# A change to a kernel

A Trainium2 kernel in raw Bass. Each change is traced through the code before it is run; then its result is given, and at the end why.

## The inputs

From the reference program:

~~~python
D_MODEL = 1024
BATCH = 1
SEQ = 1024
DEPTH = 1
HEAD_DIM = 64
A_HEADS = 8
B_HEADS = 8
IDX_HEADS = 8
IDX_DIM = 64
DILATED_PATTERNS = ((128, 1), (512, 4), (2048, 16))
TOPK_MAX = 256
D_A = A_HEADS * HEAD_DIM
D_B = B_HEADS * HEAD_DIM
D_FF = ((8 * D_MODEL + 767) // 768) * 256
ROPE_THETA = 10000.0
RMS_EPS = 1e-6
BLOCK = 128
ATTN_SCALE = HEAD_DIM ** -0.5
IDX_SCALE = (IDX_DIM ** -0.5) * (IDX_HEADS ** -0.5)
IN_SPLITS = (D_A, D_A, D_A, D_B, HEAD_DIM, HEAD_DIM, IDX_HEADS * IDX_DIM, IDX_DIM, IDX_HEADS, D_MODEL, D_MODEL)
IN_OFFSETS = tuple(int(o) for o in np.cumsum(IN_SPLITS)[:-1])
D_IN = int(sum(IN_SPLITS))
MLA_HEADS = 4
MLA_NOPE = 128
MLA_ROPE = 64
MLA_V = 128
Q_LORA = D_MODEL // 4
KV_LORA = D_MODEL // 8
MLA_QK = MLA_NOPE + MLA_ROPE
MLA_WIDTH = MLA_HEADS * MLA_V
DIFF_HEADS = 4
DIFF_D = 64
DIFF_V = 2 * DIFF_D
DIFF_QK_WIDTH = DIFF_HEADS * 2 * DIFF_D
DIFF_WIDTH = DIFF_HEADS * DIFF_V
MIX_WIDTH = MLA_WIDTH + DIFF_WIDTH
D_FF_2 = 4 * D_MODEL
def setup_inputs(seed=0):
    out = dict(first_inputs(seed))
    for name, value in second_inputs(seed + 1).items():
        if name != "x":
            out[name + "_2"] = value
    return out
def setup_inputs(seed=0):
    import zlib
    import numpy as np
    out = dict(_drawn_inputs(seed))
    spreads = {}
    factors = {'norm_mix': 4.861,
     'norm_ffn': 2.951,
     'attn_norm_w_2': 2.816,
     'q_a_norm_w_2': 8.0,
     'kv_a_norm_w_2': 8.0,
     'mla_q_norm_w_2': 8.0,
     'mla_k_norm_w_2': 8.0,
     'diff_q_norm_w_2': 5.674,
     'diff_k_norm_w_2': 6.226,
     'diff_out_norm_w_2': 41.178,
     'mlp_norm_w_2': 9.195}
    for name, (base, spread) in spreads.items():
        noise = np.random.default_rng([zlib.crc32(name.encode()), seed]).standard_normal(out[name].shape)
        drawn = base * np.exp(spread * noise) if base else spread * noise
        out[name] = __import__('jax').numpy.asarray(drawn.astype(out[name].dtype))
    for name, factor in factors.items():
        out[name] = (out[name] * factor).astype(out[name].dtype)
    return out
~~~

## The kernel

This version passes the check below. Parts that the changes do not touch are left out, as marked.

~~~python
from contextlib import ExitStack
import math
import numpy as np
import concourse.bass as bass
from concourse import mybir
F32 = mybir.dt.float32
F32R = mybir.dt.float32r
I32 = mybir.dt.int32
ACT = mybir.ActivationFunctionType
ALU = mybir.AluOpType
AX = mybir.AxisListType
P = 128
T = 1024
D = 1024
QT = T // P
DC = D // P
HALF = 512
CH = P * DC
# ... lines 19 to 58 left out
        self.sem, self.known, self.count = sem, known, 0
    def mark(self, *key, by=1):
        self.count += by
        self.known[key] = self.count
        return self.sem, by
    def at(self, *key):
        return self.sem, self.known.get(key, 1) if self.known is not None else 1
# ... lines 66 to 75 left out
def _emit(nc, ctx, known, a):
    base0 = (nc.sbuf_base + 63) // 64 * 64
    def at(name, offset, shape, dt=F32):
        return nc.alloc_sbuf_tensor_at(name, shape, dt, offset=base0 + offset)
    K = 1024
    G1, G2, WB, M0, X0, R0 = 0, 64 * K, 128 * K, 152 * K, 152 * K + 7424, 184 * K + 7424
    g1h, g1l = at("g1_hi", G1, [P, DC, T], F32R), at("g1_lo", G1 + 32 * K, [P, DC, T], F32R)
    g2h, g2l = at("g2_hi", G2, [P, DC, T], F32R), at("g2_lo", G2 + 32 * K, [P, DC, T], F32R)
    w_raw = [at(f"w_raw{s}", WB + 4 * K * s, [P, CH]) for s in range(2)]
    w_hi = [at(f"w_hi{s}", WB + 8 * K + 4 * K * s, [P, CH], F32R) for s in range(2)]
    w_lo = [at(f"w_lo{s}", WB + 16 * K + 4 * K * s, [P, CH], F32R) for s in range(2)]
    r_rep = at("r_rep", M0, [P, T])
# ... lines 88 to 102 left out
    xres = at("x_res", X0, [P, DC, T])
# ... lines 104 to 133 left out
    ta, tb = at("t_a", R0, [P, T]), at("t_b", R0 + 4 * K, [P, T])
    NB = {"x": X0, "r": R0, "y": X0 + 16 * K}
    nb = {k: {"sq": [at(f"sq_{k}{s}", o + 4 * K * s, [P, T]) for s in range(2)],
# ... lines 137 to 156 left out
    mqr = [at(f"mqr{p}", G1 + o * K, [P, T]) for p, o in enumerate((32, 56))]
    krz, qrt, qrl = (at(n, G1 + 40 * K, [P, T], dt) for n, dt in (("kr_z", F32), ("q_rope", F32), ("q_rope_lo", F32R)))
    sqn = at("sqn", G1 + 48 * K, [P, T])
    ssq = at("ss_q", G1 + 56 * K, [P, T])
    mrt, sskv = at("mrt", G1 + 52 * K, [P, T]), at("ss_kv", G1 + 52 * K, [P, T])
# ... lines 162 to 168 left out
    yst = [at(f"yst{s}", R0 + 4 * K * s, [P, QT, P]) for s in range(2)]
    B11, T1, B21, B22, T2, T4, T3 = range(7)
    A11, S1, A12, S4, S2, A22, S3 = range(7)
    B_AT = {B11: G2, T1: G2 + 8 * K, B21: G2 + 16 * K, T2: G2 + 24 * K, B22: G1, T4: G1 + 8 * K, T3: G1 + 16 * K}
# ... lines 173 to 179 stand in the diff
        return [[at(f"a_{n}{p}{q}", o[q] + d * K, [P, HALF], dt) for q in range(7)]
                for n, d, dt in (("hi", 0, F32R), ("lo", 2, F32R), ("raw", 2, F32))]
    a_ops = [a_slots(p) for p in range(2)]
    s2t = at("s2_raw", R0 + 12 * K, [P, HALF])
    READ_AT = {2: 1, 4: 2, 3: 3, 6: 5, 5: 7}
    big = [ctx.enter_context(nc.psum_tensor(f"big{s}", [P, T], F32)) for s in range(2)]
    tbank = [ctx.enter_context(nc.psum_tensor(f"tbank{s}", [P, HALF], F32)) for s in range(2)]
    obank = [ctx.enter_context(nc.psum_tensor(f"obank{s}", [P, HALF], F32)) for s in range(2)]
# ... lines 188 to 193 left out
    a_spill = dram("a_spill", [4 * DC, P, T])
    def sig(name):
        return Signal(ctx.enter_context(nc.semaphore(name)), known.setdefault(name, {}))
    w_in_dma = [sig(f"w_loaded{s}") for s in range(2)]
    s_whi, s_wlo = sig("w_hi_done"), sig("w_lo_done")
    s_big = sig("big_done")
    s_rel = sig("big_released")
# ... lines 201 to 228 left out
    s_yh, s_yl = sig("y_hi"), sig("y_lo")
    s_mm, s_msq = sig("max_prepared"), sig("head_squares")
    s_hn = sig("head_normed")
# ... lines 232 to 238 stand in the diff
    s_fn, s_si, s_xlo = sig("act_formed"), sig("silu_done"), sig("act_lo")
    s_asp = [sig(f"act_spilled{n}") for n in range(2)]
    s_rl = [sig(f"act_loaded{n}") for n in range(DC)]
    s_xres, s_fin = sig("x_reloaded"), sig("lambda_ready")
    w_in, w_in2 = a["w_in"][0], a["w_in_2"][0]
    def cols(w, c0, n=P, k0=0, kn=None):
        kn = w.shape[0] if kn is None else kn
        return w[k0:k0 + kn, c0:c0 + n].rearrange("(k p) m -> p k m", p=P)
    def raw(s, k, m, o=0):
        return w_raw[s][:, o:o + k * m].rearrange("p (k m) -> p k m", k=k)
    pieces = {}
    def std(name, w, c0, k0=0, kn=None):
        kn_ = w.shape[0] if kn is None else kn
        pieces[name] = lambda s: [(raw(s, kn_ // P, P), cols(w, c0, P, k0, kn_))]
    def mixed(name, w, parts):
        pieces[name] = lambda s: [(raw(s, DC, P)[:, :, m0:m0 + n], cols(w, c0, n)) for m0, c0, n in parts]
# ... lines 255 to 278 left out
    OUT_OF = {"mlp1": "out", "mlp2": "out2"}
# ... lines 280 to 308 left out
    add = lambda *x: S.append(x)
# ... lines 310 to 383 left out
    def attend(units, filler, late, before=None):
# ... lines 385 to 429 left out
        for part in range(2):
# ... lines 431 to 454 left out
    for tiles, after in zip(batches[1:], ranks[1:]):
# ... lines 456 to 541 left out
        if stage in ("rope", "lin"):
            return x[0]
        if stage in ("kiwi", "kbvb", "uqr"):
# ... lines 545 to 549 left out
        if stage in ("up", "mh", "out"):
# ... lines 551 to 556 left out
        elif stage in ("mlp1", "mlp2"):
# ... lines 558 to 567 left out
    def last_outs(stage):
        return [W["out%s%d" % ("" if stage == "mlp1" else "2_", j)] for j in (DC - 2, DC - 1)]
# ... lines 570 to 573 left out
    def block_source(q, raw0, raw1):
        return {A11: raw0[:, 0:HALF], A12: raw0[:, HALF:T], A22: raw1[:, HALF:T], S2: s2t[:, :]}.get(q)
    def slot_free(stage, q, n):
        if n:
            return s_st.sem, s_st.base(stage) + 7 * (n - 1) + q + 1
        w = last_outs(stage)
        return s_big.at("w", w[0]) if q < 2 else (s_big.at("w", w[1]) if q < 4 else s_big.at("ss", "ffn" if stage == "mlp1" else "mlp2"))
# ... lines 581 to 617 left out
    def score_key(s, ti, part=-1):
# ... lines 619 to 621 left out
    def tgroups(st):
        last = st["tiles"][1] if st["causal"] else QT - 1
# ... lines 624 to 649 left out
    def nb_of(key):
        if key in ("q_a", "kv_a"):
            return nb["y"]
        if key == "attn2":
            return nb["f"]
        return nb["x" if key == "mix" else "r"]
# ... lines 656 to 659 left out
    def head_norm(which, h):
        n, m = nb["y" if h else "f"], 0 if which == "dq" else 1
        return n["sq"][m], n["rt"] if h else nb["f"]["ss"]
    def ss_of(key):
# ... lines 664 to 670 stand in the diff
    def load_bias(sp, h):
        sp.wait_ge(*s_brep.at(3))
        rows = b_spill[h][127:127 + P * (2 * T - 1)].rearrange("(p m) -> p m", p=P)
        sp.dma_start(dbias[h % 2][:, :], rows[:, 0:SPAN]).then_inc(*s_bl[h % 2].mark(h, by=16))
# ... lines 675 to 682 left out
    def _(pe):
        tn, on, pn = [0], [0], [0]
        holder, used, turn = [None, None], [0, 0], [0]
        job = {}
        def finished(b):
            turn[0] += 1
            used[b] = turn[0]
        def take(key, by):
            b = 1 - job["bank"] if job and job["bank"] is not None else (0 if used[0] <= used[1] else 1)
            if holder[b] is not None:
                last, reader = holder[b]
                pe.wait_ge(*reader.at(*last))
# ... lines 695 to 725 left out
        def weight_job(name, key, m, terms, by=s_rel, end=True):
# ... lines 727 to 739 left out
        def full_product(key, by, terms, ready=None):
# ... lines 741 to 771 left out
        for stage, *x in S:
# ... lines 773 to 823 left out
            elif stage == "v_t":
                name, = x
                src = vf if name[0] == "v" else (dvf if name[0] == "d" else mvf)
# ... lines 827 to 874 left out
            elif stage == "pv":
                s, part = x
# ... lines 877 to 880 left out
                groups = tgroups(st)
# ... lines 882 to 940 left out
            elif stage in BLOCKED:
                one = stage == "mlp1"
                out_stage, key, NJ = OUT_OF[stage], "ffn" if one else "mlp2", n_jobs(stage)
                ah, al, _ = a_ops[last_outs(stage)[1] % 2]
                st0 = s_st.loop(stage, total=7 * NJ)
                al0, ar0, dr0 = s_al.base(stage), s_ar.base(stage), s_dr.base(stage)
                p0 = 0 if used[0] <= used[1] else 1
                banks = [tbank[0][:, :], tbank[1][:, :], obank[0][:, :], obank[1][:, :], big[p0][:, 0:HALF], big[p0][:, HALF:T], big[1 - p0][:, 0:HALF]]
                def block_product(q, at_job):
                    pe.wait_ge(s_al.sem, at_job(7, al0 + q + 1))
# ... lines 951 to 957 left out
                for q in range(7):
# ... lines 959 to 961 left out
                    if q == 6:
                        last, reader = holder[1 - p0]
                        pe.wait_ge(*reader.at(*last))
                    block_product(q, lambda m, c: c)
                    if q == 0:
                        sum_of_squares(key)
                        assert pair[("ss", key)] == p0
                with pe.Fori(1, NJ, 1) as i:
                    for q in range(7):
                        if q < 2:
                            pe.wait_ge(s_ar.sem, i * 2 + (ar0 + q - 1))
# ... lines 973 to 980 stand in the diff
                    b1 = s_big.loop(stage, "down", gi, total=DC)
                    r1 = s_rel.base(stage, "down", gi)
                    with pe.Fori(0, DC // 2, 1) as i:
                        for u in range(2):
# ... lines 985 to 992 stand in the diff
                        s_big.known[("w", w1 + n)] = b1 + n + 1
                        s_big.known[(stage, "down", gi, n)] = b1 + n + 1
                for n in range(DC):
                    s_big.known[(stage, n)] = b1 + n + 1
# ... lines 997 to 1002 stand in the diff
                groups = groups1 if one else groups2
                pe.wait_ge(*s_nl.at("ffn" if one else "mlp2", DC - 1))
                for key, by in holder:
                    pe.wait_ge(*by.at(*key))
                p0 = 0 if used[0] <= used[1] else 1
                for gi, (f0, fn) in enumerate(groups):
                    w0 = W[f"gate{f0}" if one else f"up2_{f0}"]
                    n_up = 2 * fn if one else fn
                    last = gi == len(groups) - 1
                    b0 = s_big.loop(stage, "up", gi, total=n_up)
                    r0 = s_rel.base(stage, "up", gi)
                    with pe.Fori(0, n_up // 2, 1) as i:
                        for u in range(2):
                            pe.wait_ge(s_wlo.sem, i * 2 + (w0 + u + 1))
                            pe.wait_ge(s_rel.sem, i * 2 + (r0 + u - 1))
                            passes(big[(p0 + u) % 2], P, (w0 + u) % 2, chunk_terms(g2h, g2l)).then_inc(s_big.sem, 1)
# ... lines 1019 to 1025 left out
                    with pe.Fori(0, n_down // 2, 1) as i:
                        for u in range(2):
# ... lines 1028 to 1030 left out
                            passes(big[(p0 + u) % 2], P, (w1 + u) % 2, chunk_terms(g1h, g1l, fn, ready=ready)).then_inc(s_big.sem, 1)
# ... lines 1032 to 1073 left out
    def _(act):
        tn, pn, rn = [0], [0], [0]
        pt_log = []
        def split(w):
# ... lines 1078 to 1082 left out
            act.activation(w_hi[w % 2][:, :], w_raw[w % 2][:, :], ACT.Copy).then_inc(*s_whi.mark(w))
        def norm(key, j, xj, ready, gain, dest, free=(), scale=1.0):
# ... lines 1085 to 1089 left out
            last = key in ("ffn", "mlp2") and j == DC - 1
            for part in ("square", "hi") if last else ("hi", "square"):
                if part == "hi" and dest is not None:
                    act.activation(dest, xj, ACT.Copy, scale=gains[:, g:g + 1]).then_inc(*s_nh.mark(key, j))
                if part == "square":
                    if j >= 2:
                        act.wait_ge(*s_ss.at(key, j - 2))
# ... lines 1097 to 1106 stand in the diff
            act.activation(ah[q][:, :], az[q][:, :] if src is None else src, ACT.Copy).then_inc(*s_ah.mark(stage, q, n))
        def read_bank(key, dest, width, free=()):
            act.wait_ge(*s_tb.at(*key))
            for f in free:
                act.wait_ge(*f)
            src = tbank[tn[0] % 2][:, 0:width]
            if len(dest.shape) == 3:
                src = src.rearrange("p (i m) -> p i m", i=dest.shape[1])
            act.activation(dest, src, ACT.Copy).then_inc(*s_te.mark(*key))
            tn[0] += 1
        def root(key, mean, dest, free=(), final=None):
            final = dest if final is None else final
# ... lines 1119 to 1126 left out
            act.activation(final, dest, ACT.Exp, scale=-0.5).then_inc(*s_r.mark(*key))
# ... lines 1128 to 1153 left out
        for stage, *x in S:
# ... lines 1155 to 1236 left out
            elif stage == "pv":
                s, part = x
# ... lines 1239 to 1263 left out
            elif stage == "up":
# ... lines 1265 to 1269 left out
                act.activation(g1h[:, j, :], ta[:, :], ACT.Copy).then_inc(*s_mgh.mark("m", j))
            elif stage in blocked_outs:
# ... lines 1272 to 1275 left out
                def square():
                    if j >= 2:
                        act.wait_ge(*s_ss.at(key, j - 2))
                    act.activation(nb_of(key)["sq"][j % 2][:, :], xres[:, j, :], ACT.Square).then_inc(*s_sq.mark(key, j))
# ... lines 1280 to 1311 left out
            elif stage in BLOCKED:
                one = stage == "mlp1"
                out_stage, NJ = OUT_OF[stage], n_jobs(stage)
                if one:
                    act.preload_act_table(ACT.Silu)
                groups = groups1 if one else groups2
                st0 = s_st.base(stage)
                s_ar.loop(stage, total=0)
                w1 = first_down(stage)
                def read(m, q, dest, scale=1.0):
                    act.wait_ge(s_st.sem, st0 + 7 * m + q + 1)
                    act.activation(dest, tbank[q][:, :], ACT.Copy, scale=scale).then_inc(*s_ar.mark(stage, m, q))
                def act_hi(gi, k):
                    gh, gl = down_buffers(stage, gi)
                    f = (groups[gi][0] + k)
# ... lines 1327 to 1340 stand in the diff
                        for q in (S2, A22):
                            weight_hi(stage, q, 0)
                        act.wait_ge(*s_bf.at(out_stage, T3))
# ... lines 1344 to 1350 stand in the diff
                        split(w1)
                        for k in range(2):
                            act_hi(0, k)
# ... lines 1354 to 1357 left out
                    if ahead:
                        for q in (S4, S2):
                            weight_hi(stage, q, m + 1)
                    else:
                        for k in range(4, 6):
                            act_hi(0, k)
                    if ahead:
# ... lines 1365 to 1371 stand in the diff
                    act_hi(0, k)
                for gi in range(len(groups)):
                    for j in range(DC):
                        if gi or j:
                            split(w1 + DC * gi + j + 1)
                        if gi + 1 < len(groups) and j < groups[gi + 1][1]:
                            act_hi(gi + 1, j)
                        if gi == len(groups) - 1 and one:
                            norm("final", j, xres[:, j, :], s_rel.at("mlp1", j), "final", None)
                            g = GAINS["final"][0] + j
                            norm("attn2", j, xres[:, j, :], s_rel.at("mlp1", j), "both", g2h[:, j, :],
                                 scale=gains[:, g:g + 1])
            elif stage in ("out", "out2"):
                j, = x
                norm("ffn" if stage == "out" else "mlp2", j, xres[:, j, :], s_rel.at(stage, j),
                     "ffn" if stage == "out" else "mlp2", g2h[:, j, :])
            elif stage in ("mlp1", "mlp2"):
# ... lines 1389 to 1391 left out
                for gi, (f0, fn) in enumerate(groups1 if one else groups2):
                    last = gi == len(groups1 if one else groups2) - 1
# ... lines 1394 to 1401 left out
                    with act.Fori(0, n_up // 2, 1) as i:
                        for u in range(2):
# ... lines 1404 to 1406 left out
                            act.activation(w_hi[sl][:, :], w_raw[sl][:, :], ACT.Copy).then_inc(s_whi.sem, 1)
                            if one and u == 0:
                                act.wait_ge(s_rel.sem, i * 2 + (r0 + 1))
                                act.activation(tsil[:, :], tg[:, :], ACT.Silu).then_inc(s_sg.sem, 1)
# ... lines 1411 to 1426 left out
                    else:
                        l1 = [w_in_dma[s].base("before", w1) for s in range(2)]
                        s_whi.count += DC
                        with act.Fori(0, DC // 2, 1) as i:
                            for u in range(2):
# ... lines 1432 to 1434 left out
                                act.activation(w_hi[sl][:, :], w_raw[sl][:, :], ACT.Copy).then_inc(s_whi.sem, 1)
# ... lines 1436 to 1449 left out
            elif stage == "dnorm":
                which, h = x
                _, rt = head_norm(which, h)
# ... lines 1453 to 1497 left out
    def _(dve):
# ... lines 1499 to 1502 left out
        on = [0]
# ... lines 1504 to 1557 left out
        for stage, *x in S:
# ... lines 1559 to 1778 left out
            elif stage == "nm":
# ... lines 1780 to 1788 left out
                for ti, i, _ in lanes(st, unit)[0:1]:
                    nk = keys(st, i)
                    c = 4 * (n % 2) + 2 * ti
                    p0 = st["prob"][0][n % 2][:, ti, 0:nk]
                    dve.wait_ge(*s_ex.at(*s, ti, maps - 1))
                    step(dve.reciprocal(rc[:, c:c + maps], sm[:, c:c + maps]), "rc", s, ti)
                    if maps == 1:
                        dve.tensor_scalar(p0, p0, rc[:, c:c + 1], None, ALU.mult).then_inc(*s_nrm.mark(s, ti))
# ... lines 1797 to 1802 left out
            elif stage == "oc":
# ... lines 1804 to 1811 left out
                else:
                    dve.tensor_copy(st["y"], obank[on[0] % 2][:, 0:2 * P]).then_inc(*s_oe.mark(s))
                on[0] += 1
            elif stage in ("ysplit", "y2split"):
                for j in x or range(DC):
                    if stage == "y2split":
                        src, hi, lo, key = (ym[:, j, :] if j < 4 else yd[:, j - 4, :]), g1h[:, j, :], g1l[:, j, :], ("y2", j)
                    else:
                        src, hi, lo, key = (ya[:, j, :] if j < 4 else yb[:, j - 4, :]), g2h[:, j, :], g2l[:, j, :], (j,)
                    dve.wait_ge(*s_yh.at(*key))
                    dve.tensor_tensor(lo, src, hi.bitcast(F32), ALU.subtract).then_inc(*s_yl.mark(*key))
            elif stage == "up":
# ... lines 1824 to 1829 left out
                dve.tensor_tensor(ta[:, :], ta[:, :], tb[:, :], ALU.add).then_inc(*s_mg.mark(j))
                dve.wait_ge(*s_mg.at(j))
            elif stage in ("out", "out2"):
# ... lines 1833 to 1836 left out
                dve.tensor_tensor(xres[:, j, :], big[pair[(stage, j)]][:, :], xres[:, j, :], ALU.add).then_inc(*s_rel.mark(stage, j))
                dve.wait_ge(*s_rel.at(stage, j))
                if stage not in blocked_outs:
                    norm_lo(key, j, xres[:, j, :], key, g2h[:, j, :], g2l[:, j, :])
                else:
                    block_operands(stage, key, j)
            elif stage in BLOCKED:
                one = stage == "mlp1"
                out_stage, NJ = OUT_OF[stage], n_jobs(stage)
                groups = groups1 if one else groups2
                p0 = pair[(stage, "p0")]
                st0 = s_st.base(stage)
                s_dr.loop(stage, total=0)
                def block_lo(q):
                    dve.wait_ge(*(s_bh.at(out_stage, q, 3) if q == T2 else s_bh.at(out_stage, q)))
# ... lines 1852 to 1858 stand in the diff
                    if isinstance(other, int):
                        dve.wait_ge(s_st.sem, st0 + 7 * m + other + 1)
                    dve.tensor_tensor(dest, one_, banks[other] if isinstance(other, int) else other, op).then_inc(*s_dr.mark(stage, m, what))
                def act_lo(gi, k):
                    gh, gl = down_buffers(stage, gi)
                    f = groups[gi][0] + k
# ... lines 1865 to 1888 stand in the diff
                    if final:
                        for k in range(2):
                            act_lo(0, k)
# ... lines 1892 to 1899 stand in the diff
                            act_lo(0, k)
# ... lines 1901 to 1913 stand in the diff
                        if gi + 1 < len(groups) and j < groups[gi + 1][1]:
                            act_lo(gi + 1, j)
# ... lines 1916 to 1923 stand in the diff
                            norm_lo("attn2", j, xres[:, j, :], "both", g2h[:, j, :], g2l[:, j, :])
            elif stage in ("mlp1", "mlp2"):
                one = stage == "mlp1"
                for gi, (f0, fn) in enumerate(groups1 if one else groups2):
                    last = gi == len(groups1 if one else groups2) - 1
                    p0 = pair[(stage, "p0", gi)]
# ... lines 1930 to 1933 left out
                    if one:
                        with dve.Fori(0, fn, 1) as i:
                            dve.wait_ge(s_big.sem, i * 2 + (b0 + 1))
                            dve.wait_ge(s_sg.sem, i + g0)
                            dve.tensor_tensor(tg[:, :], big[p0][:, :], r_rep[:, :], ALU.mult).then_inc(s_rel.sem, 1)
# ... lines 1939 to 1941 left out
                            dve.tensor_tensor(tact[:, :], big[1 - p0][:, :], tsil[:, :], ALU.mult).then_inc(s_rel.sem, 1)
                    else:
                        v0 = s_dv.loop(stage, gi, total=n_up)
                        with dve.Fori(0, n_up // 2, 1) as i:
                            for u in range(2):
                                dve.wait_ge(s_big.sem, i * 2 + (b0 + u + 1))
                                dve.wait_ge(s_dv.sem, i * 2 + (v0 + u))
                                dve.tensor_tensor(tg[:, :], big[(p0 + u) % 2][:, :], r_rep[:, :], ALU.mult).then_inc(s_rel.sem, 1)
# ... lines 1950 to 1977 left out
            elif stage in ("dnorm", "donorm"):
# ... lines 1979 to 1985 left out
                rt = head_norm(which, h)[1] if stage == "dnorm" else nb["y"]["rt"]
# ... lines 1987 to 1996 left out
            elif stage == "mn2":
# ... lines 1998 to 2000 left out
                if which == "q":
# ... lines 2002 to 2005 left out
                    src, dest, weight, root_ = mqr[h // 2][r, :], qrt[r, :], gains[r, g:g + 1], mrt[r, :]
                else:
                    src, dest, weight, root_ = krb[:, :], rkz[h % 2][:, :], gains[:, g:g + 1], mrt[:, :]
# ... lines 2009 to 2014 left out
            elif stage == "mn3" and x[0] == "k":
                h = x[1]
                dve.wait_ge(*s_mhi.at("k", "rope", h))
                dve.tensor_tensor(rkl[h % 2][:, :], rkz[h % 2][:, :], rk[h % 2][:, :].bitcast(F32), ALU.subtract).then_inc(*s_mlk.mark("k", h))
                dve.wait_ge(*s_mhi.at("k", h))
                dve.tensor_tensor(knl[h % 2][:, :], kz[h % 2][:, :], knh[h % 2][:, :].bitcast(F32), ALU.subtract).then_inc(*s_mlk.mark("kr", h))
# ... lines 2021 to 2027 left out
    def _(pool):
        def split(w):
# ... lines 2030 to 2033 left out
            pool.tensor_tensor(w_lo[s][:, :], w_raw[s][:, :], w_hi[s][:, :].bitcast(F32), ALU.subtract).then_inc(*s_wlo.mark(w))
        def weight_sum(stage, n, q, a, b, op, *waits):
            for w in waits:
                pool.wait_ge(*w)
            dest = s2t if q == S2 else a_ops[last_outs(stage)[1] % 2][2][q]
# ... lines 2039 to 2066 stand in the diff
                return
            n = nb_of(key)
            pool.wait_ge(*s_sq.at(key, j))
            sq = n["sq"][j % 2][:, :]
# ... lines 2071 to 2088 left out
        for stage, *x in S:
# ... lines 2090 to 2095 left out
            elif stage == "gate" or (stage == "lin" and x[0][:2] == "va"):
                z, name = (gst(x[0]) if stage == "gate" else vf), chunk_of(stage, x)
                pool.wait_ge(*s_arel.at(name))
                pool.tensor_tensor(z[:, :], z[:, :], r_rep[:, :], ALU.mult).then_inc(*s_gt.mark(name))
# ... lines 2100 to 2112 left out
            elif stage == "mn3" and x[0] == "q":
# ... lines 2114 to 2117 left out
                pool.tensor_tensor(qrl[r, :], qrt[r, :], rq[h % 2][r, :].bitcast(F32), ALU.subtract).then_inc(*s_mlq.mark("rope", h))
                pool.wait_ge(*s_mhi.at("q", h))
                pool.wait_ge(*s_mlq.at("rope", h))
                pool.tensor_tensor(qnl[h % 2][:, :], qz[h % 2][:, :], qnh[h % 2][:, :].bitcast(F32), ALU.subtract).then_inc(*s_mlq.mark("q", h))
            elif stage == "up":
                j, = x
                pool.wait_ge(*s_mgh.at("m", j))
                pool.tensor_tensor(g1l[:, j, :], ta[:, :], g1h[:, j, :].bitcast(F32), ALU.subtract).then_inc(*s_mgl.mark("m", j))
# ... lines 2126 to 2132 left out
            elif stage in BLOCKED:
                NJ, w1 = n_jobs(stage), first_down(stage)
# ... lines 2135 to 2140 left out
                pool.wait_ge(s_st.sem, st0 + 7 * (NJ - 1) + 2)
# ... lines 2142 to 2154 left out
            elif stage in ("mlp1", "mlp2"):
                one = stage == "mlp1"
                for gi, (f0, fn) in enumerate(groups1 if one else groups2):
                    last = gi == len(groups1 if one else groups2) - 1
# ... lines 2159 to 2198 left out
    def _(sp):
# ... lines 2200 to 2207 left out
        def column(name, col, rows, src, n=1, done=s_cst[3]):
# ... lines 2209 to 2250 left out
        for stage, *x in S:
# ... lines 2252 to 2284 left out
            elif stage == "ysplit":
# ... lines 2286 to 2292 left out
                sp.dma_start(xres[:, :, :], x_spill.rearrange("j p t -> p j t")).then_inc(*s_xres.mark("out", by=16))
# ... lines 2294 to 2299 left out
            elif stage in BLOCKED:
                one = stage == "mlp1"
                NJ, w1 = n_jobs(stage), first_down(stage)
# ... lines 2303 to 2332 stand in the diff
                for k in range(groups[0][1]):
                    if k % 2 == 0:
                        sp.wait_ge(s_st.sem, st0 + 7 * (NJ - 1) + (1, 2, 3, 5)[k // 2])
                    reload(0, k)
                spill(NJ - 1)
                for gi in range(len(groups)):
                    for j in range(DC):
                        load(w1 + DC * gi + j + 2)
                        if gi + 1 < len(groups) and j < groups[gi + 1][1]:
                            if gi and j == 0:
                                sp.wait_ge(*s_big.at(stage, "down", gi - 1, DC - 1))
                            elif j == 0:
                                for n in (NJ - 2, NJ - 1):
                                    sp.wait_ge(*s_asp[n % 2].at(stage, n))
                                sp.wait_ge(s_st.sem, st0 + 7 * NJ)
                            reload(gi + 1, j)
            elif stage in ("mlp1", "mlp2"):
                one = stage == "mlp1"
                for gi, (f0, fn) in enumerate(groups1 if one else groups2):
# ... lines 2352 to 2357 left out
                    with sp.Fori(skip, n_up // 2, 1) as i:
                        for u in range(2):
                            sp.wait_ge(s_wlo.sem, i * 2 + (w0 + u - 1))
                            f = (i + f0) * P if one else (i * 2 + (f0 + u)) * P
                            src = ups[u].rearrange("(k p) m -> p k m", p=P)[:, :, bass.ds(f, P)]
                            sp.dma_start(raw((w0 + u) % 2, DC, P), src).then_inc(w_in_dma[(w0 + u) % 2].sem, 16)
# ... lines 2364 to 2368 left out
                    down = a["w_down"][0] if one else a["w_down_2"][0]
                    with sp.Fori(0, DC // 2, 1) as i:
                        for u in range(2):
                            sp.wait_ge(s_wlo.sem, i * 2 + (w1 + u - 1))
                            src = down[P * f0:P * (f0 + fn), :].rearrange("(k p) m -> p k m", p=P)[:, :, bass.ds((i * 2 + u) * P, P)]
                            sp.dma_start(raw((w1 + u) % 2, fn, P), src).then_inc(w_in_dma[(w1 + u) % 2].sem, 16)
# ... lines 2375 to 2382 left out
            elif stage == "x1":
                j, = x
                sp.wait_ge(*s_hn.at("x1", j))
                sp.dma_start(x_spill[j], xres[:, j, :]).then_inc(*s_sp[j % 2].mark("x1", j, by=16))
# ... lines 2387 to 2403 left out
            elif stage == "y2split" and x[0] == Y2_ORDER[-1]:
# ... lines 2405 to 2407 left out
                sp.dma_start(xres[:, :, :], x_spill.rearrange("j p t -> p j t")).then_inc(*s_xres.mark("out2", by=16))
# ... lines 2409 to 2432 left out
~~~

## The check

Each version is built for the chip and then run in the instruction-level simulator with its race detector on. The run must end, and the outputs must be finite and agree with the reference within bounds. A version can fail by a data race, a semaphore race, a deadlock, NaN or inf, wrong values, a read of memory that it has not written, or a refusal by the build. The simulator fills memory that was never written with NaN and refuses most reads of bytes that still belong to an earlier tile. The race detector takes semaphore waits and drains, with what follows from them, as order. Queue order serves between TensorE's matmuls and transposes, except in the row-tile case below; on another engine it does not order a compute instruction's write after an earlier compute instruction's read, whatever the distance. It also counts as data races, when nothing orders them, two engines on one PSUM bank and 32-partition quadrant, reads included; two matmuls from different row tiles of one tiling mode into one bank and quadrant; and two Pool instructions in which different Q7 cores both read or both write the same 16 partitions, the cores being counted from each operand's start partition. A wait on an engine's compute instruction covers its earlier compute instructions. Most reads of SBUF or PSUM bytes last written under another tensor's name are refused, padding included.

## Change 1, to the kernel above

~~~diff
--- before.py
+++ after.py
@@ -173,7 +173,8 @@
     bh = [at(f"b_hi{q}", B_AT[q], [P, 4, HALF], F32R) for q in range(7)]
     bl = [at(f"b_lo{q}", B_AT[q] + 32 * K, [P, 4, HALF], F32R) for q in range(7)]
     bz = [at(f"b_raw{q}", B_AT[q] + 32 * K, [P, 4, HALF]) for q in range(7)]
-    crow = [[at(f"c{s}{r}", G1 + (24 + 32 * s + 4 * r) * K, [P, T]) for r in range(2)] for s in range(2)]
+    crow = [at(f"c{r}", G1 + (24 + 4 * r) * K, [P, T]) for r in range(2)]
+    u_raw = [w_raw, [at(f"u_raw{t}", G1 + (56 + 4 * t) * K, [P, CH]) for t in range(2)]]
     def a_slots(p):
         o = [WB + (8 + 4 * (1 - p)) * K, WB + (16 + 4 * (1 - p)) * K, WB + (8 + 4 * p) * K, WB + (16 + 4 * p) * K,
              R0, R0 + 4 * K, R0 + 8 * K]
@@ -232,7 +233,7 @@
     s_mhi, s_mlq, s_mlk, s_mlo = sig("head_hi"), sig("query_lo"), sig("key_lo"), sig("query_rope_lo_placed")
     s_ptu = sig("pt_used")
     s_bf, s_bh, s_blo = sig("block_formed"), sig("block_hi"), sig("block_lo")
-    s_ur = [sig(f"up_weights_loaded{n}") for n in range(2)]
+    s_ur = [[sig(f"up_weights_loaded{s}{t}") for t in range(2)] for s in range(2)]
     s_as, s_ah, s_al = sig("weight_sum"), sig("weight_block_hi"), sig("weight_block_lo")
     s_st = sig("product_done")
     s_ar, s_dr = sig("product_read_act"), sig("product_read_dve")
@@ -664,7 +665,7 @@
         return {"kv_a": sskv, "q_a": ssq}.get(key) or nb_of(key)["ss"]
     def root_of(key):
         if {"ffn": "mlp1", "mlp2": "mlp2"}.get(key) in BLOCKED:
-            return nb["f"]["rt"]
+            return crow[1]
         return nb_of(key)["rt"]
     def r_of(key):
         return {"kv_a": rkv, "final": r_fin}.get(key, r_rep)
@@ -973,8 +974,7 @@
                         else:
                             pe.wait_ge(s_dr.sem, i * 7 + (dr0 - 7 + READ_AT[q]))
                         block_product(q, lambda m, c: i * m + c)
-                for b in range(2):
-                    finished(p0 if b == 0 else 1 - p0)
+                p0 = 1 - p0
                 for gi, (f0, fn) in enumerate(groups1 if one else groups2):
                     gh, gl = down_buffers(stage, gi)
                     w1 = first_down(stage) + DC * gi
@@ -985,8 +985,7 @@
                             pe.wait_ge(s_wlo.sem, i * 2 + (w1 + u + 1))
                             pe.wait_ge(s_rel.sem, i * 2 + (r1 + u - 1))
                             if gi == 0:
-                                pe.wait_ge(s_dr.sem, dr0 + 7 * NJ)
-                                pe.wait_ge(s_ar.sem, ar0 + 2 * NJ)
+                                pe.wait_ge(s_dr.sem, dr0 + 7 * (NJ - 1) + (7 if u else READ_AT[6]))
                             ready = (lambda k: s_xlo.at(stage, f0 + k)) if u == 0 else (lambda k: None)
                             passes(big[(p0 + u) % 2], P, (w1 + u) % 2, chunk_terms(gh, gl, fn, ready=ready)).then_inc(s_big.sem, 1)
                     for n in range(DC):
@@ -997,6 +996,7 @@
                     pair[(stage, n)] = (p0 + n) % 2
                     holder[(p0 + n) % 2] = ((stage, n), s_rel)
                     finished((p0 + n) % 2)
+                pe.wait_ge(s_ar.sem, ar0 + 2 * NJ)
                 pair[(stage, "p0")] = p0
             elif stage in ("mlp1", "mlp2"):
                 one = stage == "mlp1"
@@ -1097,10 +1097,10 @@
                     act.activation(n["sq"][j % 2][:, :], xj, ACT.Square, scale=scale).then_inc(*s_sq.mark(key, j))
         def weight_hi(stage, q, n):
             ah, _, az = a_ops[last_outs(stage)[1] % 2]
-            src = block_source(q, *w_raw)
+            src = block_source(q, *u_raw[n % 2])
             if q in (A11, A12, A22):
                 for t in range(2):
-                    act.wait_ge(*s_ur[t].at(stage, n))
+                    act.wait_ge(*s_ur[n % 2][t].at(stage, n))
             else:
                 act.wait_ge(*s_as.at(stage, q, n))
             act.wait_ge(*slot_free(stage, q, n))
@@ -1327,14 +1327,16 @@
                     act.wait_ge(*s_rl[k].at(stage, f))
                     act.activation(gh[:, k, :], gl[:, k, :].bitcast(F32), ACT.Copy).then_inc(*s_mgh.mark(stage, f))
                 for m in range(NJ):
-                    c = crow[m % 2]
                     ahead = m + 1 < NJ
-                    if m >= 2:
-                        act.wait_ge(*s_asp[m % 2].at(stage, m - 2))
-                    if m == 1:
+                    if m and ahead:
+                        weight_hi(stage, A11, m + 1)
+                        weight_hi(stage, S1, m + 1)
+                    if m:
+                        act.wait_ge(*s_asp[(m - 1) % 2].at(stage, m - 1))
+                    else:
                         act.wait_ge(*s_r.at("ss", "ffn" if one else "mlp2"))
-                    read(m, 0, c[1][:, 0:HALF])
-                    read(m, 1, c[1][:, HALF:T], -1.0)
+                    read(m, 0, crow[1][:, 0:HALF])
+                    read(m, 1, crow[1][:, HALF:T], -1.0)
                     if m == 0:
                         act.wait_ge(*s_bf.at(out_stage, T4))
                         act.activation(bh[T4][:, :, :], bz[T4][:, :, :], ACT.Copy).then_inc(*s_bh.mark(out_stage, T4))
@@ -1344,7 +1346,7 @@
                         act.activation(bh[T3][:, :, :], bz[T3][:, :, :], ACT.Copy).then_inc(*s_bh.mark(out_stage, T3))
                         weight_hi(stage, S3, 0)
                     if ahead:
-                        for q in (A11, S1, A12):
+                        for q in (A11, S1, A12) if m == 0 else (A12,):
                             weight_hi(stage, q, m + 1)
                     else:
                         act.wait_ge(s_st.sem, st0 + 7 * m + 1)
@@ -1365,7 +1367,7 @@
                         weight_hi(stage, A22, m + 1)
                     if one:
                         act.wait_ge(*s_fn.at(stage, m, 0))
-                        act.activation(c[0][:, :], c[0][:, :], ACT.Silu).then_inc(*s_si.mark(stage, m))
+                        act.activation(crow[0][:, :], crow[0][:, :], ACT.Silu).then_inc(*s_si.mark(stage, m))
                     if ahead:
                         weight_hi(stage, S3, m + 1)
                 for k in range(6, groups[0][1]):
@@ -1852,7 +1854,8 @@
                     dve.wait_ge(*s_bf.at(out_stage, T3))
                     dve.tensor_tensor(bl[q][:, :, :], bz[q][:, :, :], bh[q][:, :, :].bitcast(F32),
                                       ALU.subtract).then_inc(*s_blo.mark(out_stage, q))
-                banks = {2: obank[0][:, :], 3: obank[1][:, :], 4: big[p0][:, 0:HALF], 5: big[p0][:, HALF:T], 6: big[1 - p0][:, 0:HALF]}
+                banks = {2: obank[0][:, :], 3: obank[1][:, :], 4: big[1 - p0][:, 0:HALF], 5: big[1 - p0][:, HALF:T], 6: big[p0][:, 0:HALF]}
+                c11, c12, c21, c22 = (crow[r][:, HALF * h:HALF * h + HALF] for r in range(2) for h in range(2))
                 def add(m, what, dest, one_, other, *waits, op=ALU.add):
                     for w in waits:
                         dve.wait_ge(*w)
@@ -1865,24 +1868,19 @@
                     dve.wait_ge(*s_mgh.at(stage, f))
                     dve.tensor_tensor(gl[:, k, :], gl[:, k, :].bitcast(F32), gh[:, k, :].bitcast(F32),
                                       ALU.subtract).then_inc(*s_xlo.mark(stage, f))
-                def scale_row(m, r, done):
-                    dve.wait_ge(*done)
-                    dve.tensor_tensor(crow[m % 2][r][:, :], crow[m % 2][r][:, :], r_rep[:, :], ALU.mult).then_inc(*s_fn.mark(stage, m, 2 * r))
                 def form(m, r):
-                    c = crow[m % 2]
-                    dve.wait_ge(*s_fn.at(stage, m, 2 * r))
+                    c = crow[r][:, :]
                     if one:
                         dve.wait_ge(*s_si.at(stage, m))
-                        ins = dve.tensor_tensor(c[1][:, :], c[1][:, :], c[0][:, :], ALU.mult)
+                        ins = dve.tensor_tensor(c, c, crow[0][:, :], ALU.mult)
                     else:
-                        ins = dve.scalar_tensor_tensor(out=c[r][:, :], in0=c[r][:, :], scalar=0.0, in1=c[r][:, :], op0=ALU.max, op1=ALU.mult)
-                    ins.then_inc(*s_fn.mark(stage, m, 2 * r + 1))
+                        ins = dve.scalar_tensor_tensor(out=c, in0=c, scalar=0.0, in1=c, op0=ALU.max, op1=ALU.mult)
+                    ins.then_inc(*s_fn.mark(stage, m, r))
                 block_lo(T2)
                 for m in range(NJ):
-                    c, final = crow[m % 2], m == NJ - 1
-                    c11, c12, c21, c22 = c[0][:, 0:HALF], c[0][:, HALF:T], c[1][:, 0:HALF], c[1][:, HALF:T]
+                    final = m == NJ - 1
                     at_ = lambda what: s_dr.at(stage, m, what)
-                    add(m, "c11", c11, c21, 2, s_ar.at(stage, m, 0), *([s_asp[m % 2].at(stage, m - 2)] if m >= 2 else []))
+                    add(m, "c11", c11, c21, 2, s_ar.at(stage, m, 0))
                     if m == 0:
                         block_lo(T4)
                         block_lo(T3)
@@ -1892,8 +1890,10 @@
                     add(m, "u2", c21, c21, 4, at_("c11"))
                     add(m, "p3", c12, c21, 3, at_("u2"), op=ALU.subtract)
                     add(m, "c12", c12, c12, c22, at_("p3"), s_ar.at(stage, m, 1))
-                    scale_row(m, 0, at_("c12"))
-                    if not one:
+                    dve.wait_ge(*at_("c12"))
+                    if one:
+                        dve.tensor_tensor(crow[0][:, :], crow[0][:, :], r_rep[:, :], ALU.mult).then_inc(*s_fn.mark(stage, m, 0))
+                    else:
                         form(m, 0)
                     if final:
                         for k in range(2, 4):
@@ -1901,13 +1901,16 @@
                     add(m, "u3", c21, c21, 6, at_("p3"))
                     add(m, "c22", c22, c22, c21, at_("u3"))
                     add(m, "c21", c21, c21, 5, at_("c22"))
+                    dve.wait_ge(*at_("c21"))
                     if final:
                         for k in range(4, 6):
                             act_lo(0, k)
-                    scale_row(m, 1, at_("c21"))
                     form(m, 1)
                 for k in range(6, groups[0][1]):
                     act_lo(0, k)
+                if not one:
+                    dve.tensor_tensor(r_rep[:, :], r_rep[:, :], r_rep[:, :], ALU.mult).then_inc(*s_fn.mark(stage, "square"))
+                    dve.wait_ge(*s_fn.at(stage, "square"))
                 for gi in range(len(groups)):
                     s_rel.known[(stage, "down", gi)] = s_rel.count
                     for j in range(DC):
@@ -1916,8 +1919,13 @@
                         dve.wait_ge(*s_big.at(stage, "down", gi, j))
                         if gi:
                             dve.wait_ge(*s_rel.at(stage, "part", gi - 1, j))
-                        last = gi == len(groups) - 1
-                        dve.tensor_tensor(xres[:, j, :], big[(p0 + j) % 2][:, :], xres[:, j, :],
+                        last, scaled_part = gi == len(groups) - 1, (ta, tb)[j % 2]
+                        if gi or j >= 2:
+                            dve.wait_ge(*(s_rel.at(stage, "part", gi, j - 2) if j >= 2 and not last else (
+                                s_rel.at(stage, j - 2) if j >= 2 else s_rel.at(stage, "part", gi - 1, DC - 2 + j))))
+                        dve.tensor_tensor(scaled_part[:, :], big[(p0 + j) % 2][:, :], r_rep[:, :], ALU.mult).then_inc(*s_fn.mark(stage, "down", gi, j))
+                        dve.wait_ge(*s_fn.at(stage, "down", gi, j))
+                        dve.tensor_tensor(xres[:, j, :], scaled_part[:, :], xres[:, j, :],
                                           ALU.add).then_inc(*(s_rel.mark(stage, j) if last else s_rel.mark(stage, "part", gi, j)))
                         if last and one:
                             dve.wait_ge(*s_rel.at(stage, j))
@@ -2039,28 +2047,29 @@
             pool.tensor_tensor(dest[:, :], a, b, op).then_inc(*s_as.mark(stage, q, n))
         def weight_lo(stage, n, q):
             ah, al, az = a_ops[last_outs(stage)[1] % 2]
-            src = block_source(q, *w_raw)
+            src = block_source(q, *u_raw[n % 2])
             pool.wait_ge(*s_ah.at(stage, q, n))
             if q in (S1, S4, S3):
                 pool.wait_ge(*s_as.at(stage, S2 if q == S1 else q, n))
             pool.tensor_tensor(al[q][:, :], az[q][:, :] if src is None else src, ah[q][:, :].bitcast(F32),
                                ALU.subtract).then_inc(*s_al.mark(stage, n, q))
         def weight_lo_early(stage, n):
-            az = a_ops[last_outs(stage)[1] % 2][2]
-            weight_sum(stage, n, S1, w_raw[1][:, 0:HALF], w_raw[1][:, HALF:T], ALU.add,
-                       s_ur[0].at(stage, n), s_ur[1].at(stage, n), slot_free(stage, S1, n))
-            weight_sum(stage, n, S2, az[S1][:, :], w_raw[0][:, 0:HALF], ALU.subtract, s_as.at(stage, S1, n),
+            az, (raw0, raw1) = a_ops[last_outs(stage)[1] % 2][2], u_raw[n % 2]
+            weight_sum(stage, n, S1, raw1[:, 0:HALF], raw1[:, HALF:T], ALU.add,
+                       s_ur[n % 2][0].at(stage, n), s_ur[n % 2][1].at(stage, n), slot_free(stage, S1, n))
+            weight_sum(stage, n, S2, az[S1][:, :], raw0[:, 0:HALF], ALU.subtract, s_as.at(stage, S1, n),
                        *([s_al.at(stage, n - 1, S2)] if n else []))
             weight_lo(stage, n, A11)
             weight_lo(stage, n, S1)
         def weight_lo_middle(stage, n):
-            weight_sum(stage, n, S4, s2t[:, :], w_raw[0][:, HALF:T], ALU.subtract, slot_free(stage, S4, n))
+            weight_sum(stage, n, S4, s2t[:, :], u_raw[n % 2][0][:, HALF:T], ALU.subtract, slot_free(stage, S4, n))
             weight_lo(stage, n, A12)
             weight_lo(stage, n, S4)
         def weight_lo_late(stage, n):
+            raw0, raw1 = u_raw[n % 2]
             weight_lo(stage, n, S2)
             weight_lo(stage, n, A22)
-            weight_sum(stage, n, S3, w_raw[1][:, 0:HALF], w_raw[0][:, 0:HALF], ALU.subtract, slot_free(stage, S3, n))
+            weight_sum(stage, n, S3, raw1[:, 0:HALF], raw0[:, 0:HALF], ALU.subtract, slot_free(stage, S3, n))
             weight_lo(stage, n, S3)
         def add_squares(key, j):
             if key in ("ffn", "mlp2") and j == DC - 1:
@@ -2303,30 +2312,32 @@
                 groups = groups1 if one else groups2
                 st0 = s_st.base(stage)
                 def up_weights(n):
-                    if n:
-                        sp.wait_ge(*s_al.at(stage, n - 1, S3))
+                    if n >= 2:
+                        sp.wait_ge(*s_al.at(stage, n - 2, S3))
+                    elif n:
+                        sp.wait_ge(*s_big.at("w", last_outs(stage)[1]))
                     else:
                         sp.wait_ge(s_wlo.sem, last_outs(stage)[1] + 1)
                     for t in range(2):
                         w, f = ((a["w_gate"][0], a["w_up"][0])[t], n) if one else (a["w_up_2"][0], 2 * n + t)
-                        sp.dma_start(raw(t, DC, P), cols(w, P * f)).then_inc(*s_ur[t].mark(stage, n, by=16))
+                        sp.dma_start(u_raw[n % 2][t][:, :].rearrange("p (k m) -> p k m", k=DC), cols(w, P * f)).then_inc(*s_ur[n % 2][t].mark(stage, n, by=16))
                 def spill(n):
-                    sp.wait_ge(*s_fn.at(stage, n, 3))
+                    sp.wait_ge(*s_fn.at(stage, n, 1))
                     if one:
-                        sp.dma_start(a_spill[n], crow[n % 2][1][:, :]).then_inc(*s_asp[n % 2].mark(stage, n, by=16))
+                        sp.dma_start(a_spill[n], crow[1][:, :]).then_inc(*s_asp[n % 2].mark(stage, n, by=16))
                     else:
                         for r in range(2):
-                            sp.dma_start(a_spill[2 * n + r], crow[n % 2][r][:, :]).then_inc(*s_asp[n % 2].mark(stage, n, by=16))
+                            sp.dma_start(a_spill[2 * n + r], crow[r][:, :]).then_inc(*s_asp[n % 2].mark(stage, n, by=16))
                 def reload(gi, k):
                     f = groups[gi][0] + k
                     sp.wait_ge(*s_asp[(f if one else f // 2) % 2].at(stage, f if one else f // 2))
                     sp.dma_start(down_buffers(stage, gi)[1][:, k, :].bitcast(F32), a_spill[f]).then_inc(*s_rl[k].mark(stage, f, by=16))
                 up_weights(0)
-                for n in range(1, NJ):
+                up_weights(1)
+                for n in range(2, NJ):
                     up_weights(n)
-                    if n >= 2:
-                        spill(n - 2)
-                sp.wait_ge(*s_al.at(stage, NJ - 1, S3))
+                    spill(n - 2)
+                sp.wait_ge(*s_al.at(stage, NJ - 2, S3))
                 load(w1)
                 load(w1 + 1)
                 spill(NJ - 2)
~~~

### Trace

1. Hunks in order:
   - `crow` drops from two pairs to one, at G1+24K and G1+28K. `u_raw` = [`w_raw`, two tiles at G1+56K and G1+60K].
   - `s_ur` becomes four semaphores.
   - `root_of` returns `crow[1]` in blocked stages.
   - PE: `p0 = 1 - p0` replaces the `finished` calls. The first down products wait on `s_dr` at +5 or +7, and the `s_ar` wait moves to the end.
   - ACT: `weight_hi` uses `u_raw[n % 2]`. A11 and S1 of the next job move up, waits on `s_asp(m-1)` and `s_r` move, and Silu runs on `crow[0]`.
   - DVE: `banks` is remapped, `scale_row` goes, `form` changes, `r_rep` is squared for mlp2, and the down output is scaled through `ta`/`tb`.
   - Pool: raw operands come from `u_raw[n % 2]`.
   - SP: prefetch is two deep, spills use the single `crow`, and `load(w1)` waits on job NJ-2.

2. New addresses. `B_AT` puts B22, T4, T3 at G1, +8K, +16K, each 8 KiB, with their low halves at +32K, +40K, +48K. These end at +24K and +56K, so `crow` at 24K–32K and `u_raw[1]` at 56K–64K miss them. `g1l` chunks 6 and 7 held 56K–64K earlier. `up_weights(1)` waits `s_big.at("w", last_outs(stage)[1])`, the final out product. The DMA then writes the tile under its own name before any read.

3. Numbers of jobs. D_FF = (8959 // 768) * 256 = 2816, so mlp1 has 22 chunks and 22 jobs; `D_FF_2` = 4096 gives 16 jobs of two. The last job is odd in both and uses `u_raw[1]`, so `w_raw` is last used by NJ-2. `load(w1)` waits `s_al.at(stage, NJ - 2, S3)`; Pool's low parts waited on `s_ah`, so ACT's reads of those tiles are covered.

4. Can SP and ACT wait on each other over the single `crow`? SP runs up 0, up 1, up 2, spill 0, up 3, spill 1. `up_weights(m + 1)` needs `s_al(m-1, S3)`, and then `spill(m - 1)` follows. ACT at trip m issues A11 and S1 of m+1, whose load precedes `spill(m - 1)` on SP, and only then waits for that spill. For m = 1 this needs up 2, released by S3 of job 0. For m = 21 `ahead` is false and `spill(20)` follows `load(w1 + 1)`. No printed wait closes a cycle.

5. `crow` reuse. ACT waits `s_asp[(m - 1) % 2].at(stage, m - 1)` before overwriting `crow[1]`. DVE's first write of `crow[0]`, `c11`, waits `s_ar.at(stage, m, 0)`, which follows that wait. The spill is therefore finished before either row is rewritten, including m = 1.

6. Root into `crow[1]`. ACT waits `s_r.at("ss", ...)` before `read(0, 0, ...)`, so the temporary is finished. The call to `root` is in a line left out; the old wait at m = 1 only shows that it came before that point. No failure is shown here.

7. PE banks. Product 6 lay in `big[1 - p0]` and products 4 and 5 in `big[p0]`. After the flip, down chunk 0 takes the bank of product 6 and waits for 7*(NJ-1)+5. The DVE order c11, u2, p3, c12, u3, c22, c21 makes that u3, which reads product 6. Chunk 1 waits for +7, c21, which reads product 5. The DVE map uses the flipped `p0`, so each read meets its own bank.

8. Arithmetic. For mlp1, row 0 is multiplied by r before Silu, row 1 is not, and r is applied to each token column after the linear down product. For mlp2, relu squared pulls out r squared, and `r_rep` is squared once before the down loop, with a wait. `r_rep` is read after `s_ar` of job 0, which follows `s_r`. Values agree.

9. Prefetch counts. `s_ur[n % 2][t]` keeps jobs 0, 2, 4 on one semaphore and 1, 3, 5 on another; the load of n waits for Pool's use of n-2. `s_asp` is likewise awaited at its full total before the next trip's spill on it. No two in-flight loads share a count.

10. Who else uses the bytes of `ta` and `tb` in the down loop? The declaration is `ta, tb = at("t_a", R0, [P, T]), at("t_b", R0 + 4 * K, [P, T])`. `NB` has `"r": R0`, and its squares are `at(f"sq_{k}{s}", o + 4 * K * s, [P, T])`. So `sq_r0` is exactly `t_a` and `sq_r1` exactly `t_b`. In the last group of mlp1, ACT runs `norm("final", j, ...)`; `nb_of("final")` falls through to `nb["r"]`. ACT thus writes squares at R0 + 4K*(j % 2), and Pool's `add_squares` waits `s_sq` and takes `n["sq"][j % 2]`. The removed DVE form added PSUM directly to `xres` and never touched R0.

11. By hand in the last group, for j = 0 to 2. DVE at j = 0 writes `t_a`, adds it into `xres`, and marks `s_rel("mlp1", 0)`. ACT then writes `sq_r0` for final j = 0, and Pool is due to read it. DVE j = 1 uses `t_b`. DVE j = 2 writes `t_a` after `s_big` and `s_rel.at(stage, 0)`, the latter DVE's own mark. Does anything put Pool's read of `sq_r0` before this write?

12. `norm_lo("attn2", j, ...)` must follow ACT's `g2h` write, which is behind the final norm on ACT; that can order ACT's write of `sq_r0` before DVE's j = 2. ACT waits for Pool only under `if j >= 2`, with `s_ss.at(key, j - 2)`: its final norm of j = 2 waits for square 0, and that norm itself starts after DVE marks j = 2. So Pool's read of square 0 has no printed edge to DVE's overwrite. The same lag repeats at j = 4, where ACT's norm of j = 3 waited only for square 1. The body of `norm_lo` is left out, but no printed argument names Pool's square sum. PE's down product waits on `s_wlo`, a different Pool product.

13. If Pool is late it would also meet bytes written as `t_a` under `sq_r0`, but that depends on timing; the missing order does not. For mlp2 the final norms are absent (`and one`), so the overlap is mlp1's alone.

14. Weighing: banks, prefetch, single `crow` and arithmetic hold up. The fault is the reuse of R0 by DVE against Pool's reads of the final squares, unordered on every schedule by the printed waits. The forecast is a data race in the mlp1 down loop.

Verdict before the run: it fails with a data race (chance of passing: 13 in 100).

### Result

The version passed the check. It also gave the right result on a Trainium2 chip.

## Why change 1 passed

A near version failed with a semaphore race:

~~~text
SemaphoreRace: SP (I-20853) increments semaphore 175:up_weights_loaded0 from 16 to 32 and is not ordered after Activation (I-11558)'s wait for it >= 16, which can be met by SP (I-20850) (incremented it to 16) and also by this update: on hardware the wait may pass after either.
~~~

From that version to this one:

~~~diff
--- before.py
+++ after.py
@@ -234,5 +234,5 @@
     s_ptu = sig("pt_used")
     s_bf, s_bh, s_blo = sig("block_formed"), sig("block_hi"), sig("block_lo")
-    s_ur = [sig(f"up_weights_loaded{n}") for n in range(2)]
+    s_ur = [[sig(f"up_weights_loaded{s}{t}") for t in range(2)] for s in range(2)]
     s_as, s_ah, s_al = sig("weight_sum"), sig("weight_block_hi"), sig("weight_block_lo")
     s_st = sig("product_done")
@@ -1101,5 +1101,5 @@
             if q in (A11, A12, A22):
                 for t in range(2):
-                    act.wait_ge(*s_ur[t].at(stage, n))
+                    act.wait_ge(*s_ur[n % 2][t].at(stage, n))
             else:
                 act.wait_ge(*s_as.at(stage, q, n))
@@ -2057,5 +2057,5 @@
             az, (raw0, raw1) = a_ops[last_outs(stage)[1] % 2][2], u_raw[n % 2]
             weight_sum(stage, n, S1, raw1[:, 0:HALF], raw1[:, HALF:T], ALU.add,
-                       s_ur[0].at(stage, n), s_ur[1].at(stage, n), slot_free(stage, S1, n))
+                       s_ur[n % 2][0].at(stage, n), s_ur[n % 2][1].at(stage, n), slot_free(stage, S1, n))
             weight_sum(stage, n, S2, az[S1][:, :], raw0[:, 0:HALF], ALU.subtract, s_as.at(stage, S1, n),
                        *([s_al.at(stage, n - 1, S2)] if n else []))
@@ -2321,5 +2321,5 @@
                     for t in range(2):
                         w, f = ((a["w_gate"][0], a["w_up"][0])[t], n) if one else (a["w_up_2"][0], 2 * n + t)
-                        sp.dma_start(u_raw[n % 2][t][:, :].rearrange("p (k m) -> p k m", k=DC), cols(w, P * f)).then_inc(*s_ur[t].mark(stage, n, by=16))
+                        sp.dma_start(u_raw[n % 2][t][:, :].rearrange("p (k m) -> p k m", k=DC), cols(w, P * f)).then_inc(*s_ur[n % 2][t].mark(stage, n, by=16))
                 def spill(n):
                     sp.wait_ge(*s_fn.at(stage, n, 1))
~~~

The near version broke at the new two-deep prefetch. SP now issues `up_weights(0)` and `up_weights(1)` back to back. The second waits only on `s_big.at("w", last_outs(stage)[1])`, which says nothing about whether job 0's weights have landed or been awaited.

The near version kept `s_ur[t].mark(stage, n, by=16)`, so both loads raised one semaphore. Its message shows this: SP (I-20853) takes `up_weights_loaded0` from 16 to 32 without being ordered after Activation (I-11558)'s wait for 16. These are likely job 1's load and ACT's `s_ur[t].at(stage, 0)`. In the older kernel `up_weights(1)` waited for `s_al.at(stage, n - 1, S3)`, which follows both consumers' waits.

Here `s_ur[n % 2][t]` separates the parities. Loads n and n-2 share a semaphore, and load n is issued after `s_al.at(stage, n - 2, S3)`, which follows the ACT and Pool waits for n-2.

The message gives one side of the rule; an increment ordered after those that the wait counted is safe too. The Trainium skill's page on DMA gives the chip's reason: up to 16 engines each add one independently, so a second load in flight can fill the count early, and each in-flight slot needs its own semaphore.

The trace in hindsight. Step 12 went wrong. It put aside "PE's down product waits on `s_wlo`, a different Pool product". The check states that a wait on an engine's compute instruction covers its earlier compute instructions, so a later Pool split can carry the earlier square sum. PE chunk 2 waits `i * 2 + (w1 + u + 1)`, that is w1+3 within its group, and DVE's write of `t_a` at j = 2 waits for that chunk. ACT's printed loop issues the split of j + 1 before the final norm of j. If Pool does the same, square 0 precedes the split of chunk 2 and the overlap in R0 is ordered. Pool's order there is not printed, so this edge is likely rather than shown.

The trace assumed the lack of an edge without testing this route. Step 14's "unordered on every schedule" was therefore unsupported, and the passing version has no such race. Step 13's stale-name risk falls with it. Step 9 had the real point right: the parities are counted apart.

To carry over. When a prefetch is made one load deeper, check that each load's semaphore increment is ordered after the waits for the previous load on that semaphore, or after that load's own increments. Before calling a buffer reuse a race, follow waits on later compute instructions of the reading engine, since they cover its earlier compute instructions.
